# A change to a kernel

A Trainium2 kernel in raw Bass. Each change is traced through the code before it is run; then its result is given, and at the end why.

## The inputs

From the reference program:

~~~python
D_MODEL = 1024
BATCH = 1
SEQ = 512
DEPTH = 2
DEC_BATCH = 8
DEC_SEQ = 8
PAST_LEN = 4096
PAGE_SIZE = 128
N_A_LAYERS = DEPTH // 2
N_B_LAYERS = DEPTH - N_A_LAYERS
SSM_GROUP_WIDTH = 16
SSM_GROUPS = D_MODEL // SSM_GROUP_WIDTH
SSM_STATE = 64
SSM_CHUNK = 128
DT_MIN = 0.001
DT_MAX = 0.1
N_HEADS = 16
HEAD_DIM = 64
N_KV = 4
HEADS_PER_KV = N_HEADS // N_KV
N_BRANCH = 3
CMP_BLOCK = 32
CMP_STRIDE = 16
CMP_HIDDEN = 256
SEL_BLOCK = 64
N_SELECT = 16
WINDOW = 512
Q_BLOCK = 128
ATTN_SCALE = HEAD_DIM ** -0.5
FORCE_SCORE = 1e4
NEG_INF = -1e30
TINY = 1e-30
N_EXPERT_GROUPS = 4
EXPERTS_PER_GROUP = 8
N_EXPERTS = N_EXPERT_GROUPS * EXPERTS_PER_GROUP
TOP_K_IN_GROUP = 2
D_EXPERT = 256
MOE_ROW_BLOCK = 128
DEEPNORM_ALPHA = (2 * DEPTH) ** 0.25
DEEPNORM_BETA = (8 * DEPTH) ** -0.25
LN_EPS = 1e-5
kernel_name = 'yoco_s5_nsa_hmoe_step'
~~~

The reference program's inputs, by name, type and shape:

~~~text
x_prompt: float32 [1, 512, 1024]
x_sample: float32 [8, 8, 1024]
state_ssm: float32 [1, 8, 64, 64, 2]
cache_cmp_kv: float32 [320, 128, 2, 4, 64]
cache_slc_kv: float32 [320, 128, 2, 4, 64]
cache_win_kv: float32 [8, 512, 2, 4, 64]
page_table: int32 [8, 32]
a_w_in: float32 [1, 1024, 1024]
a_lambda_re: float32 [1, 64, 64]
a_lambda_im: float32 [1, 64, 64]
a_log_dt: float32 [1, 64]
a_b_re: float32 [1, 64, 64, 16]
a_b_im: float32 [1, 64, 64, 16]
a_c_re: float32 [1, 64, 16, 64]
a_c_im: float32 [1, 64, 16, 64]
a_d: float32 [1, 1024]
a_w_glu: float32 [1, 1024, 2048]
kv_w: float32 [1024, 1536]
cmp_pe: float32 [2, 32, 64]
cmp_w1: float32 [2, 2048, 256]
cmp_w2: float32 [2, 256, 64]
b_w_qg: float32 [1, 1024, 1072]
b_w_o: float32 [1, 1024, 1024]
moe_w_group: float32 [2, 1024, 4]
moe_w_expert: float32 [2, 1024, 32]
moe_w_gate_up: float32 [2, 32, 1024, 512]
moe_w_down: float32 [2, 32, 256, 1024]
ln_g: float32 [2, 2, 1024]
ln_b: float32 [2, 2, 1024]
~~~

## The kernel

This version passes the check below. Parts that the changes do not touch are left out, as marked.

~~~python
from contextlib import ExitStack
import numpy as np
import concourse.bass as bass
from concourse import mybir
F32 = mybir.dt.float32
F32R = mybir.dt.float32r
BF16 = mybir.dt.bfloat16
I32 = mybir.dt.int32
U32 = mybir.dt.uint32
ALU = mybir.AluOpType
ACT = mybir.ActivationFunctionType
AX = mybir.AxisListType.X
P = 128
# ... lines 14 to 27 left out
CMP_H = 256
# ... lines 29 to 50 left out
class Link:
    def __init__(self, eng, sem, base=0):
        self.eng, self.sem, self.n, self.count = eng, sem, base, 0
    def __call__(self, ins):
# ... lines 55 to 57 left out
        self.eng.wait_ge(self.sem, self.n)
class Scope:
# ... lines 60 to 67 left out
    def sb(self, name, shape, dt=F32):
        return self.ctx.enter_context(self.nc.sbuf_tensor(f"{self.name}_{name}", shape, dt))
    def banks(self, n=8, dt=F32):
        return [self.ctx.enter_context(self.nc.psum_tensor(f"{self.name}_bank{i}", [P, 512], dt)) for i in range(n)]
# ... lines 72 to 76 left out
    def sem(self, name):
        return Scope.handles(self.nc, [f"{self.name}_{name}"])[0]
# ... lines 79 to 101 left out
def s5_parameters(nc, A, ident, jmat, tab, x1, x2, y1, y2, R):
    with Scope(nc, "par") as s:
# ... lines 104 to 120 left out
        dve, t20_ready, bb_ready, turned, moved, jdone = (s.sem(n) for n in ("dve", "t20_ready", "bb_ready", "turned", "moved", "jdone"))
# ... lines 122 to 127 left out
        with nc.Block() as block:
# ... lines 129 to 143 left out
            def _(v):
# ... lines 145 to 196 left out
                for i in range(3):
                    v.wait_ge(turned, i + 1)
# ... lines 199 to 201 left out
                for i in range(4):
                    dst = x1 if i < 2 else y1
                    h = i % 2
                    v.wait_ge(turned, 4 + i)
# ... lines 206 to 215 left out
            def _(pe):
                pe.wait_ge(t20_ready, 1)
                for k in range(20):
                    ins = pe.transpose(bank[k // 8][:, 64 * (k % 8):64 * (k % 8) + 64],
                                       t20[:, k, :, :].rearrange("g r p -> g (r p)"), ident[0:64, 0:64])
                    if k in (7, 15, 19):
                        ins.then_inc(turned, 1)
                pe.wait_ge(bb_ready, 1)
                for which in range(2):
                    for w in range(16):
# ... lines 226 to 229 left out
                        if w % 8 == 7:
                            ins.then_inc(turned, 1)
# ... lines 232 to 235 left out
_INS = ['x_prompt', 'x_sample', 'state_ssm', 'cache_cmp_kv', 'cache_slc_kv', 'cache_win_kv', 'page_table',
        'a_w_in', 'a_lambda_re', 'a_lambda_im', 'a_log_dt', 'a_b_re', 'a_b_im', 'a_c_re', 'a_c_im', 'a_d', 'a_w_glu',
        'kv_w', 'cmp_pe', 'cmp_w1', 'cmp_w2', 'b_w_qg', 'b_w_o',
# ... lines 239 to 255 left out
class Split:
# ... lines 257 to 265 left out
    def all_used(self, eng, jobs):
        if jobs > 0:
            eng.wait_ge(self.used[0], (jobs + 1) // 2)
        if jobs > 1:
            eng.wait_ge(self.used[1], jobs // 2)
S5_TAB, S5_X1, S5_X2, S5_Y1, S5_Y2, S5_FREE = 0, 1280, 2304, 3328, 4352, 5376
GLU_W_OFF, GLU_FREE = 5376, 21760
def s5_inputs(nc, A, R, ident, u_dram):
    with Scope(nc, "inp") as s:
# ... lines 275 to 279 left out
        w_in, stored = s.sem("w_in"), s.sem("stored")
# ... lines 281 to 295 left out
        with nc.Block() as block:
            @block.sync
            def _(sp):
                for i in range(NT):
# ... lines 300 to 302 left out
                    if i == 1:
                        sp.dma_start(w[:, :, :], A["a_w_in"][0].rearrange("(k p) n -> p k n", p=P)).then_inc(w_in, 16)
# ... lines 305 to 309 left out
            def _(pe):
# ... lines 311 to 318 left out
                pe.wait_ge(w_in, 16)
# ... lines 320 to 328 left out
            def empty(eng, copy, me):
                for i in range(NT):
                    eng.wait_ge(full, 2 * i + me + 1)
                    turn_out(copy, i, me).then_inc(used[me], 1)
                for m in range(KT):
                    job = NJ + 2 * m + me
                    eng.wait_ge(full, job + 1)
                    copy(uT[:, m, half * me:half * me + half], bank[job % 8][:, 0:half]).then_inc(used[me], 1)
# ... lines 337 to 340 left out
            def _(act):
                empty(act, nc.scalar.copy, 1)
def s5_matrices(nc, A, R, ident, toep, et, o):
    with Scope(nc, "mat") as s:
# ... lines 345 to 357 left out
        with nc.Block() as block:
# ... lines 359 to 382 left out
            def _(act):
                for j in range(1, 16, 2):
                    act.wait_ge(full, j + 1)
                    nc.scalar.copy(et[:, 4 * j:4 * j + 4, :].rearrange("p g m -> p (g m)"),
# ... lines 387 to 389 left out
                for t in range(1, CH, 2):
                    nc.scalar.copy(toep[:, :, t, :], tt[:, t, :, :]).then_inc(used[1], 1)
# ... lines 392 to 422 left out
def s5_chunks(nc, A, R, toep, et, u_dram, hs):
    with Scope(nc, "chk") as s:
# ... lines 425 to 437 left out
        with nc.Block() as block:
# ... lines 439 to 456 left out
            def _(act):
                for j, (m, q, gs) in enumerate(jobs):
                    act.wait_ge(full, j + 1)
                    dst = (v_, y_)[m]
                    nc.scalar.copy(flat(dst[:, gs[0]:gs[-1] + 1, :]), bank[j % 8][:, 0:NC_ * len(gs)]).then_inc(used, 1)
# ... lines 462 to 482 left out
def s5_scan(nc, R, jmat, hs, ho):
    with Scope(nc, "scan") as s:
# ... lines 485 to 491 left out
        dve, turned, gs_ready, rho_ready, pooled = (s.sem(n) for n in ("dve", "turned", "gs_ready", "rho_ready", "pooled"))
        h_read = s.sem("h_read")
        Q = 8
        with nc.Block() as block:
            @block.tensor
            def _(pe):
                for q in range(8):
                    pe.matmul(bank[q][:, :], jmat[:, :], v_[:, Q * q:Q * q + Q, 0:NCP], start=True, stop=True).then_inc(turned, 1)
                for q in range(8):
                    pe.wait_ge(gs_ready, q + 1)
                    pe.matmul(bank[q][:, :], jmat[:, :], t_[:, Q * q:Q * q + Q, :], start=True, stop=True).then_inc(turned, 1)
                pe.wait_ge(h_read, 1)
                pe.matmul(bank[0][:, :], jmat[:, :], hs.rearrange("p b g -> p (b g)"), start=True, stop=True).then_inc(turned, 1)
# ... lines 505 to 512 left out
            def _(v):
                link = Link(v, dve)
                link(v.tensor_tensor(g_, v_[:, :, 0:NCP], cos_, ALU.mult))
                for q in range(8):
                    g8 = slice(Q * q, Q * q + Q)
                    v.wait_ge(turned, q + 1)
# ... lines 519 to 528 left out
                for q in range(8):
                    g8 = slice(Q * q, Q * q + Q)
                    v.wait_ge(turned, 9 + q)
# ... lines 532 to 536 left out
                v.wait_ge(turned, 17)
# ... lines 538 to 581 left out
def glu(nc, A, R, x, u_dram, y_dram, w_in):
    with Scope(nc, "glu") as s:
# ... lines 584 to 594 left out
        with nc.Block() as block:
# ... lines 596 to 634 left out
            def _(pe):
                pe.wait_ge(g_ready, KT)
                pe.wait_ge(w_in, 32)
# ... lines 638 to 648 left out
def layer_norm(nc, A, R, name, layer, which, ident, x, outs=None, x_dram=None, turn=True, weights=None):
    with Scope(nc, name) as s:
# ... lines 651 to 659 left out
        with nc.Block() as block:
# ... lines 661 to 714 left out
            def _(act):
# ... lines 716 to 720 left out
                for i, (t0, n) in enumerate(TILES):
                    for h in range(2):
                        j = 2 * i + h
                        act.wait_ge(full, j + 1)
                        nc.scalar.copy(xT[:, 4 * h:4 * h + 4, t0:t0 + n],
# ... lines 726 to 740 left out
        be, more = R(BE_OFF, NMORE, dt=I32), R(MORE_OFF, 1, dt=I32)
# ... lines 742 to 891 left out
        self.A, self.layer = A, layer
# ... lines 893 to 906 left out
        A, layer = self.A, self.layer
# ... lines 908 to 911 left out
def experts(nc, R, name, ident, weights, x_dram, y_rows):
    with Scope(nc, name) as s:
# ... lines 914 to 930 left out
        idx_ready, x_turned, xT_ready, gu_done, sg_ready, h_ready, h_turned, hT_ready, dn_done, y0_ready, y1_ready = (
            s.sem(n) for n in ("idx_ready", "x_turned", "xT_ready", "gu_done", "sg_ready", "h_ready", "h_turned", "hT_ready",
                               "dn_done", "y0_ready", "y1_ready"))
        TURNS = NPAIR // 2
        def pairs(eng, body, last=False):
            for q in range(2):
                body(0, q)
            with eng.Fori(1, TURNS - last) as i:
# ... lines 939 to 943 left out
        def after(eng, sem, n):
            if not isinstance(n, int) or n > 0:
                eng.wait_ge(sem, n)
        with nc.Block() as block:
# ... lines 948 to 959 left out
            def _(pool):
                def gather(i, q):
                    j = 2 * i + q
                    after(pool, x_turned, j - 1)
                    pool.tensor_copy(idx[q][:, 0:1], rt[:, bass.ds(j, 1)]).then_inc(idx_ready, 1)
                    pool.wait_ge(idx_ready, j + 1)
# ... lines 966 to 1040 left out
            def _(act):
                def body(i, q):
# ... lines 1043 to 1048 left out
                    nc.scalar.copy(hT[q].rearrange("p k t -> p (k t)"), BH[:, 0:2 * P]).then_inc(hT_ready, 1)
                    act.wait_ge(dn_done, j + 1)
                    after(act, y_out[q], 16 * i)
                    nc.scalar.copy(y[q][:, 512:D], BY[1][:, :]).then_inc(y1_ready, 1)
# ... lines 1053 to 1058 left out
def more_experts(nc, A, R, name, layer, ident, weights, x_dram, y_rows):
    with Scope(nc, name) as s:
        rt_more = R(RT_MORE_OFF, NMORE, dt=I32, np_=RB)
        be, more = R(BE_OFF, NMORE, dt=I32), R(MORE_OFF, 1, dt=I32)
# ... lines 1063 to 1071 left out
        w_in, x_in, y_out, gather_go, idx_ready, x_turned, xT_ready, gu_done, sg_ready, h_ready, h_turned, hT_ready, dn_done, y_ready = (
            s.sem(n) for n in ("w_in", "x_in", "y_out", "gather_go", "idx_ready", "x_turned", "xT_ready", "gu_done", "sg_ready",
                               "h_ready", "h_turned", "hT_ready", "dn_done", "y_ready"))
        own_wait = s.sem("own_wait")
        def if_more(eng, first, body):
            n = eng.value_load(more[0:1, 0:1], min_val=0, max_val=NMORE)
            with eng.If(n > 0):
                body(0, True)
                with eng.Fori(1, NMORE) as b:
# ... lines 1081 to 1083 left out
        with nc.Block() as block:
            @block.sync
            def _(sp):
                def load(b, first):
# ... lines 1088 to 1090 left out
                    sp.dma_start(weights.gate_up[0][0], A["moe_w_gate_up"][layer, bass.ds(e, 1)].rearrange("o (k p) n -> p (o k) n", p=P)).then_inc(w_in, 16)
                    sp.dma_start(weights.down[0][0], A["moe_w_down"][layer, bass.ds(e, 1)].rearrange("o (k p) n -> p (o k) n", p=P)).then_inc(w_in, 16)
# ... lines 1093 to 1096 left out
            def _(pool):
                def gather(b, first):
                    if not first:
                        pool.wait_ge(x_turned, b)
                    pool.tensor_copy(idx[:, 0:1], rt_more[:, bass.ds(b, 1)]).then_inc(idx_ready, 1)
                    pool.wait_ge(idx_ready, b + 1)
# ... lines 1103 to 1107 left out
            def _(pe):
                def body(b, first):
# ... lines 1110 to 1116 left out
                    pe.wait_ge(w_in, 32 * b + 32)
# ... lines 1118 to 1159 left out
            def _(act):
                def body(b, first):
# ... lines 1162 to 1168 left out
                    nc.scalar.copy(hT.rearrange("p k t -> p (k t)"), BH[:, 0:2 * RB]).then_inc(hT_ready, 1)
# ... lines 1170 to 1195 left out
HR = 4096
# ... lines 1197 to 1219 left out
                v.wait_ge(made, 1)
                link(v.tensor_scalar(p8[:, :], pi[:, :], 7, None, ALU.bitwise_and))
                link(v.tensor_scalar(p32[:, :], pi[:, :], 31, None, ALU.bitwise_and))
                link(v.tensor_copy(f8[:, :], p8[:, :]))
                link(v.tensor_copy(f32_[:, :], p32[:, :]))
                v.wait_ge(p_in, 16 * 20)
                link(v.tensor_scalar(part[:, 0:1], f8[:, :], 2.0, None, ALU.mult))
                link(v.tensor_scalar(part[:, 1:2], part[:, 0:1], 1.0, None, ALU.add))
                for i in range(2):
                    v.tensor_scalar(idx_cmp[:, :].rearrange("p (b s h) -> p b s h", s=2, h=2)[:, :, i, :],
                                    raw1[:, :].rearrange("p (b h) -> p b h", h=2), 16.0, part[:, i:i + 1], ALU.mult, ALU.add)
                link(v.tensor_scalar(idx_slc[:, :], raw2[:, :], 32.0, f32_[:, 0:1], ALU.mult, ALU.add))
def compress_cache(nc, A, ident, idx_cmp, pe_bias, ck_dram, cv_dram, spare_rows):
    with Scope(nc, "cc") as s:
        raw = Region(s.sb("raw", [P, 4 * HR]))(0, 2, 2, HR)
        w1 = raw[:, 1].rearrange("p h (j t c) -> p (h j) t c", j=1, t=16)
        w1_hi, w1_lo = s.sb("w1_hi", [P, 2, 16, CMP_H], F32R), s.sb("w1_lo", [P, 2, 16, CMP_H], F32R)
        NR = 4
        hi, lo = s.sb("hi", [P, NR, NKV, 258], F32R), s.sb("lo", [P, NR, NKV, 258], F32R)
        hid = [s.sb(f"hid{i}", [P, 2, 2, 256]) for i in range(2)]
        w2 = s.sb("w2", [P, 2, 2, HD])
        peT = s.sb("peT", [P, 2, 16])
        ck, cv = s.sb("ck", [P, 2, 256]), s.sb("cv", [P, 2, 256])
        idx = s.sb("idx", [P, 4], I32)
        zero, zero_pair = s.sb("zero", [RB, D]), s.sb("zero_pair", [P, 2])
        bank = s.banks()
        BT, BM, BO = bank[0:2], bank[3:7], bank[7]
        names = ("w_in", "w2_in", "idx_ready", "turned", "hi_moved", "lo_moved", "mm_done", "hid_ready", "out_done", "out_moved", "pb",
                 "zeroed", "w_hi", "w_split", "gather_go", "own_wait", "spare_zeroed", "spare_out")
        (w_in, w2_in, idx_ready, turned, hi_moved, lo_moved, mm_done, hid_ready, out_done, out_moved, pb,
         zeroed, w_hi, w_split, gather_go, own_wait, spare_zeroed, spare_out) = (s.sem(n) for n in names)
        raw_in = [s.sem(f"raw_in{i}") for i in range(4)]
        stored = [s.sem(f"stored{i}") for i in range(2)]
        cache = A["cache_cmp_kv"].rearrange("n (i s) k g d -> (n i) (s k g d)", s=8)
        AHEAD = NR - 1
        with nc.Block() as block:
            @block.gpsimd
            def _(pool):
                def gather(b, first=False):
                    for i in range(4):
                        if not first:
                            pool.wait_ge(raw_in[i], 16 * b)
                    col = idx_cmp[:, 0:4] if first else idx_cmp[:, bass.ds(4 * b, 4)]
                    pool.tensor_copy(idx[:, :], col).then_inc(idx_ready, 1)
                    pool.wait_ge(idx_ready, b + 1)
                    for part in range(2):
                        if first and part == 1:
                            pool.wait_ge(w_split, 1)
                        if not first:
                            pool.wait_ge(turned, 32 * b - 8 + 8 * part)
                            pool.sem_inc(gather_go, 1)
                        for h in range(2):
# ... lines 1272 to 1286 stand in the diff
                with sp.Fori(0, DEC_B) as b:
                    sp.wait_ge(out_moved, 4 * b + 2)
                    sp.dma_start(ck_dram[bass.ds(b, 1)].rearrange("o p n -> p (o n)"), ck[:, :, :].rearrange("p a n -> p (a n)")).then_inc(stored[0], 16)
                    sp.wait_ge(out_moved, 4 * b + 4)
                    sp.dma_start(cv_dram[bass.ds(b, 1)].rearrange("o p n -> p (o n)"), cv[:, :, :].rearrange("p a n -> p (a n)")).then_inc(stored[1], 16)
                for i in range(2):
                    sp.wait_ge(stored[i], 16 * DEC_B)
# ... lines 1294 to 1302 stand in the diff
                                            peT[:, kv, t:t + 1], start=(t == 0), stop=(t == 15))
                ins.then_inc(pb, 1)
                def turn(kv, unit, st, sample):
                    job = 16 * unit + st
                    if st % 8 == 0:
                        for h in range(2):
                            pe.wait_ge(raw_in[2 * (st // 8) + h], 16 * sample + 16)
                    if not (isinstance(job, int) and job < 2):
                        pe.wait_ge(lo_moved, job - 1)
                    pe.sem_inc(own_wait, 1)
                    for gp in range(2):
                        for h in range(2):
                            o = 512 * (st % 8) + 256 * kv + P * gp
                            ins = pe.transpose(BT[st % 2][:, 256 * gp + P * h:256 * gp + P * h + P],
                                               raw[:, st // 8, h, o:o + P], ident[:, :])
                    ins.then_inc(turned, 1)
                def output(kv, unit, gp, first=False):
                    pe.wait_ge(hid_ready, 4 * unit + 2 * gp + 2)
                    if not first:
                        pe.wait_ge(out_moved, 2 * unit + gp)
                    for g2 in range(2):
                        if kv == 0:
                            for m in range(2):
                                ins = pe.matmul(BO[64 * g2:64 * g2 + 64, 0:255], w2[:, kv, m, :],
                                                hid[gp][:, m, g2, 0:255], start=(m == 0), stop=(m == 1))
# ... lines 1328 to 1334 left out
                    ins.then_inc(out_done, 1)
                def product(kv, b, first=False, last=False):
                    unit = 2 * b + kv
                    for sp_ in range(8):
                        pe.wait_ge(lo_moved, 16 * unit + 2 * sp_ + 2)
                        r = sp_ % NR
                        nxt = sp_ + AHEAD
                        for n in range(4):
                            gp, m = n // 2, n % 2
                            if sp_ == 0 and not first:
                                pe.wait_ge(hid_ready, 4 * unit + n - 3)
# ... lines 1346 to 1352 left out
                            if sp_ == 7:
                                ins.then_inc(mm_done, 1)
# ... lines 1355 to 1381 left out
            def _(act):
                def move_hi(unit, st):
                    act.wait_ge(turned, 16 * unit + st + 1)
                    for g2 in range(2):
                        ins = nc.scalar.copy(place_of(hi, g2, st), turned_rows(g2, st))
                    ins.then_inc(hi_moved, 1)
                def unit(u, kv, first=False, last=False):
                    steps = next_steps(u, kv, last)
                    for sp_ in range(8):
                        nxt = steps(sp_)
                        for n in range(4):
                            if sp_ == 7:
                                gp, m = n // 2, n % 2
                                act.wait_ge(mm_done, 4 * u + n + 1)
                                if not first:
                                    act.wait_ge(out_done, 2 * u + gp - 1)
                                nc.scalar.activation(hid[gp][:, m, :, 0:255], BM[n][:, :].rearrange("p (a c) -> p a c", a=2)[:, :, 0:255],
                                                     ACT.Gelu_apprx_tanh, bias=pe_bias[:, 2 * kv + m:2 * kv + m + 1]).then_inc(hid_ready, 1)
# ... lines 1400 to 1403 left out
                act.wait_ge(pb, 1)
                nc.scalar.copy(pe_bias[:, :], BO[:, 0:4]).then_inc(pb, 1)
                act.wait_ge(pb, 2)
# ... lines 1407 to 1414 left out
            def _(v):
                def move_lo(unit, st):
                    v.wait_ge(hi_moved, 16 * unit + st + 1)
                    for g2 in range(2):
                        ins = v.tensor_tensor(place_of(lo, g2, st), turned_rows(g2, st), place_of(hi, g2, st), ALU.subtract)
                    ins.then_inc(lo_moved, 1)
                def out(u, kv, gp, b, first=False):
                    v.wait_ge(out_done, 2 * u + gp + 1)
                    if gp == 0 and not first:
                        v.wait_ge(stored[kv], 16 * b)
                    if kv == 0:
                        ins = v.tensor_copy(ck[:, gp, 0:255], BO[:, 0:255])
                    else:
                        for h in range(2):
                            c = P - h
                            ins = v.tensor_copy(cv[0:c, h, P * gp:P * gp + P], BO[0:c, P * h:P * h + P])
                    ins.then_inc(out_moved, 1)
                def unit(b, kv, before=None, last=False):
                    u = 2 * b + kv
                    steps = next_steps(u, kv, last)
                    for sp_ in range(8):
                        nxt = steps(sp_)
                        if nxt:
                            move_lo(*nxt[0])
                        if sp_ < 2 and before is not None:
                            out(u - 1, 1 - kv, sp_, before[0], before[1])
                        if nxt:
                            move_lo(*nxt[1])
                v.memset(zero[:, :], 0.0).then_inc(spare_zeroed, 1)
                v.memset(zero_pair[:, :], 0.0).then_inc(spare_zeroed, 1)
                v.wait_ge(spare_zeroed, 2)
                v.memset(ck[:, :, 255:256], 0.0)
                v.tensor_copy(hi[:, :, :, 256:258], bc(zero_pair[:, :].unsqueeze(1).unsqueeze(1), [P, NR, NKV, 2]))
# ... lines 1448 to 1454 stand in the diff
                v.tensor_tensor(w1_lo[:, :, :, :], w1, w1_hi[:, :, :, :], ALU.subtract).then_inc(w_split, 1)
                for st in range(2 * AHEAD):
                    move_lo(0, st)
                v.wait_ge(pb, 2)
                unit(0, 0)
                unit(0, 1, (0, True))
                unit(1, 0, (0, True))
                unit(1, 1, (1, False))
                with v.Fori(2, DEC_B - 1) as b:
                    unit(b, 0, (b - 1, False))
                    unit(b, 1, (b, False))
                b = DEC_B - 1
                unit(b, 0, (b - 1, False))
                unit(b, 1, (b, False), last=True)
                for gp in range(2):
                    out(2 * b + 1, 1, gp, b)
KV_OFF = 9728
Q_OFF = KV_OFF + NT * 1536
GT_OFF = Q_OFF + 8 * TOK
A_FREE = GT_OFF + NT * 48 + 16
def projections(nc, A, R, outs, gate_dram):
    with Scope(nc, "proj") as s:
        xT = R(XT_OFF, KT, TOK)
        kv, q = R(KV_OFF, NT, 3, 512), R(Q_OFF, 8, TOK)
# ... lines 1479 to 1490 left out
        with nc.Block() as block:
# ... lines 1492 to 1543 left out
            def empty(eng, copy, me):
                for j in range(me, NKVJ, 2):
                    br, i = j // NT, j % NT
                    n = TILES[i][1]
                    eng.wait_ge(full, j + 1)
                    copy(kv[0:n, i, br, :], bank[j % 8][0:n, :]).then_inc(used[me], 1)
                for j in range(NKVJ + (NKVJ + me) % 2, NKVJ + 16, 2):
                    m, h = (j - NKVJ) // 2, (j - NKVJ) % 2
                    eng.wait_ge(full, j + 1)
                    copy(q[:, m, half * h:half * h + half], bank[j % 8][:, 0:half]).then_inc(used[me], 1)
# ... lines 1554 to 1557 left out
            def _(act):
                empty(act, nc.scalar.copy, 1)
# ... lines 1560 to 1563 left out
def compress_prompt(nc, A, R, ident, pe_bias, rows, ckp, cvp):
    with Scope(nc, "cp") as s:
# ... lines 1566 to 1568 left out
        w1 = R(A_FREE + 2 * HR + 2048, 2, 16, CMP_H)
# ... lines 1570 to 1572 left out
        raw_in, w_in, turned, moved_a, moved_v, mm_done, hid_ready, out_done, dve = (
            s.sem(n) for n in ("raw_in", "w_in", "turned", "moved_a", "moved_v", "mm_done", "hid_ready", "out_done", "dve"))
        with nc.Block() as block:
            @block.sync
            def _(sp):
                sp.dma_start(raw, rows[0].rearrange("(n s) k g d -> n (s k g d)", s=16)).then_inc(raw_in, 16)
                sp.dma_start(w1, A["cmp_w1"].rearrange("k (t p) h -> p k t h", p=P)).then_inc(w_in, 16)
                sp.dma_start(w2, A["cmp_w2"].rearrange("k (m p) d -> p k m d", p=P)).then_inc(w_in, 16)
            @block.tensor
            def _(pe):
                pe.wait_ge(raw_in, 16)
                for kv in range(2):
                    for q in range(2):
# ... lines 1586 to 1590 left out
                        ins.then_inc(turned, 1)
                pe.wait_ge(w_in, 32)
                pe.wait_ge(moved_a, 64)
                pe.wait_ge(moved_v, 64)
                for kv in range(2):
                    for m in range(2):
                        for t in range(16):
                            sh = 1 if t >= 8 else 0
                            ins = pe.matmul(bank[4 + 2 * kv + m][:, 0:NKV * 31], w1[:, kv, t, P * m:P * m + P],
                                            xt[:, kv, t % 8, :, sh:sh + 31], start=(t == 0), stop=(t == 15))
                        ins.then_inc(mm_done, 1)
                pe.wait_ge(hid_ready, 4)
# ... lines 1603 to 1610 left out
                ins.then_inc(out_done, 1)
            def move(eng, copy, sem_, g2):
                for kv in range(2):
                    for q in range(2):
                        eng.wait_ge(turned, 2 * kv + q + 1)
                        for st in range(8 * q, 8 * q + 8):
                            for gp in range(2):
                                c = 64 * (st % 8) + NS * gp
                                copy(xt[64 * (st % 2):64 * (st % 2) + 64, kv, st // 2, 2 * gp + g2, :],
                                     bank[2 * kv + q][64 * g2:64 * g2 + 64, c:c + NS]).then_inc(sem_, 1)
            @block.scalar
            def _(act):
                move(act, nc.scalar.copy, moved_a, 0)
                for kv in range(2):
                    for m in range(2):
                        act.wait_ge(mm_done, 2 * kv + m + 1)
                        nc.scalar.activation(hid[:, kv, m, :, 0:31], bank[4 + 2 * kv + m][:, 0:NKV * 31].rearrange("p (g c) -> p g c", g=NKV),
                                             ACT.Gelu_apprx_tanh, bias=pe_bias[:, 2 * kv + m:2 * kv + m + 1]).then_inc(hid_ready, 1)
            @block.vector
            def _(v):
                move(v, v.tensor_copy, moved_v, 1)
                v.wait_ge(out_done, 1)
# ... lines 1633 to 1669 left out
                link(v.tensor_scalar(cid[:, :], pi[:, :], 103, None, ALU.bitwise_and))
                link(v.tensor_copy(qf[:, :], qi[:, :]))
                link(v.tensor_copy(gl[:, :], cid[:, :]))
                link(v.tensor_scalar(hsum, qf[:, :], gl[:, 0:1], None, ALU.is_equal))
                link(v.memset(forced, 0.0))
                link(v.memset(forced[:, 0:1], 1e4))
                link(v.memset(forced[:, 64:65], 1e4))
def prompt_attention(nc, A, R, ident, ckp, cvp, cm, cma, cm01, kt_s, oT):
    with Scope(nc, "pa") as s:
        kv, q = R(KV_OFF, NT, 3, 512), R(Q_OFF, 8, TOK)
        gates = R(GT_OFF, NT, 16, 3)
        kt = R(A_FREE, 2, 2, SEQ)
        p_ = [R(A_FREE + 2048 + 1024 * i, 2, 512) for i in range(2)]
        pT = [R(A_FREE + 4096 + 1024 * i, 2, 512) for i in range(2)]
        o = R(A_FREE + 6144, 4, NH, HD)
        mx, cf = R(A_FREE + 10240, 2, 2), R(A_FREE + 10248, 2, 2)
        NSUM = 5
        sm = R(A_FREE + 13104, NSUM, 2)
        ob = R(A_FREE + 10256, 2, 2, HD)
        pc = R(A_FREE + 10512, NH, 32)
        pcT = R(A_FREE + 11024, NH, P)
        mc, sc = R(A_FREE + 13072, NH), R(A_FREE + 13088, NH)
        psS = [s.ctx.enter_context(nc.psum_tensor(f"pa_s{i}", [P, 2, 512], F32)) for i in range(2)]
        psT = [s.ctx.enter_context(nc.psum_tensor(f"pa_t{i}", [P, 512], F32)) for i in range(2)]
# ... lines 1694 to 1701 stand in the diff
        with nc.Block() as block:
            @block.tensor
            def _(pe):
                for j in range(4):
                    br, gp = j // 2, j % 2
                    for i in range(4):
                        ins = pe.transpose(psS[j // 2][:, j % 2, P * i:P * i + P], kv[:, i, 1 + br, P * gp:P * gp + P], ident[:, :])
                    ins.then_inc(k_turned, 1)
                for j in range(4):
                    br, gp = j // 2, j % 2
                    ins = pe.transpose(psO[0][:, 64 * j:64 * j + 64], kv[0:64, 4, 1 + br, P * gp:P * gp + P], ident[0:64, 0:64])
                ins.then_inc(k_turned, 1)
                for i in range(4):
                    if i == 0:
                        pe.wait_ge(k_moved, 5)
                    else:
                        pe.wait_ge(c_exp_in, i)
                    for m in range(8):
                        for g2 in range(2):
                            r = slice(64 * g2, 64 * g2 + 64)
                            ins = pe.matmul(psS[0][:, g2, 32 * m:32 * m + 31], q[r, m, P * i:P * i + P], ckp[r, m // 4, 0:31],
                                            start=True, stop=True)
                    ins.then_inc(s_done, 1)
                    pe.wait_ge(c_ready, i + 1)
                    for j in range(4):
                        if 4 * i + j >= 2:
                            pe.wait_ge(c_moved, 4 * i + j - 1)
                        for n in range(4):
                            ins = pe.transpose(psT[j % 2][0:31, P * n:P * n + P], pc[:, 4 * j + n, 0:31], ident[:, :])
                        ins.then_inc(c_turned, 1)
                    pe.wait_ge(c_moved, 4 * i + 4)
                    if i >= 1:
                        pe.wait_ge(c_gated, i)
                    for h in range(NH):
                        ins = pe.matmul(psO[h // 8][:, HD * (h % 8):HD * (h % 8) + HD], pcT[0:31, h, :],
                                        cvp[0:31, HD * (h // HPK):HD * (h // HPK) + HD], start=True, stop=True)
                    ins.then_inc(c_out, 1)
                def scores(u):
                    br, i, m, g2 = units[u]
                    r = slice(64 * g2, 64 * g2 + 64)
                    if u >= 2:
                        pe.wait_ge(p_ready, 2 * (u - 1))
                    n = P * (i + 1)
                    for e in range(2):
                        ins = pe.matmul(psS[u % 2][:, e, 0:n], q[r, m + e, P * i:P * i + P], kt[r, br, m // 4, 0:n], start=True, stop=True)
                    ins.then_inc(s_full, 1)
                def turn_p(u):
# ... lines 1749 to 1756 stand in the diff
                def outputs(u):
                    br, i, m, g2 = units[u]
                    g = 2 * (m // 4) + g2
# ... lines 1760 to 1766 stand in the diff
                    ins.then_inc(o_full, 1)
                pe.wait_ge(c_exp_in, 4)
                pe.wait_ge(c_gated, 4)
                scores(0)
                scores(1)
                for u in range(len(units)):
                    turn_p(u)
                    if u + 2 < len(units):
                        scores(u + 2)
                    outputs(u)
                pe.wait_ge(o_used, len(units))
                for i in range(4):
                    for h in range(2):
                        j = 2 * i + h
                        if j >= 2:
                            pe.wait_ge(o_moved, j - 1)
                        for k in range(4):
                            a = P * (4 * h + k)
# ... lines 1785 to 1797 stand in the diff
                    act.wait_ge(c_exp_in, i + 1)
                    nc.scalar.activation(pc[:, :, 0:31], pc[:, :, 0:31], ACT.Exp, scale=SCALE).then_inc(c_exp, 1)
                for u, (br, i, m, g2) in enumerate(units):
                    n = P * (i + 1)
                    act.wait_ge(max_ready, u + 1)
                    if u >= 2:
                        act.wait_ge(t_full, 2 * u - 2)
                    for e in range(2):
# ... lines 1806 to 1813 stand in the diff
                                   psT[j % 2][:, :].rearrange("p (k t) -> p k t", k=4)).then_inc(o_moved, 1)
            @block.vector
            def _(v):
                link = Link(v, dve)
                for j in range(4):
                    v.wait_ge(k_turned, j + 1)
                    v.tensor_copy(kt[:, j // 2, j % 2, :], psS[j // 2][:, j % 2, :]).then_inc(k_moved, 1)
                v.wait_ge(k_turned, 5)
                v.tensor_copy(kt_s.rearrange("p a b t -> p (a b t)"), psO[0][:, 0:256]).then_inc(k_moved, 1)
                for i in range(4):
                    v.wait_ge(s_done, i + 1)
                    if i >= 1:
                        v.wait_ge(c_turned, 4 * i)
                    for gp in range(2):
                        for g2 in range(2):
                            h = head(4 * gp, g2)
                            s31 = psS[0][:, g2, 0:256].rearrange("p (h c) -> p h c", h=8)[:, 4 * gp:4 * gp + 4, 0:31]
                            ins = v.tensor_tensor(pc[:, h:h + 4, 0:31], s31, bc(cma[:, i, :].unsqueeze(1), [P, 4, 31]), ALU.add)
                    link(ins)
                    link(v.tensor_reduce(mc, pc[:, :, 0:31], AX, ALU.max))
                    v.tensor_tensor(pc[:, :, 0:31], pc[:, :, 0:31], bc(mc.unsqueeze(2), [P, NH, 31]), ALU.subtract).then_inc(c_exp_in, 1)
                    v.wait_ge(c_exp, i + 1)
                    link(v.tensor_tensor(pc[:, :, 0:31], pc[:, :, 0:31], bc(cm01[:, i, :].unsqueeze(1), [P, NH, 31]), ALU.mult))
                    v.engine_nop().then_inc(c_ready, 1)
# ... lines 1838 to 1841 left out
                    for j in range(4):
# ... lines 1843 to 1845 left out
                        v.tensor_copy(pcT[0:31, 4 * j:4 * j + 4, :], psT[j % 2][0:31, :].rearrange("p (h t) -> p h t", h=4)).then_inc(c_moved, 1)
                    v.wait_ge(c_out, i + 1)
                    for h in range(2):
                        ins = v.tensor_tensor(o[:, i, 8 * h:8 * h + 8, :], psO[h][:, :].rearrange("p (h d) -> p h d", h=8),
                                              bc(sc[:, 8 * h:8 * h + 8].unsqueeze(2), [P, 8, HD]), ALU.mult)
                    ins.then_inc(c_gated, 1)
                v.wait_ge(c_gated, 4)
                def merge(u):
                    br, i, m, g2 = units[u]
                    h = head(m, g2)
                    v.wait_ge(p_ready, 2 * u + 2)
                    link(v.reciprocal(cf[:, u % 2, :], sm[:, u % NSUM, :]))
                    link(v.tensor_tensor(cf[:, u % 2, :], cf[:, u % 2, :], gates[:, i, h:h + 2, 1 + br], ALU.mult))
                    v.wait_ge(o_full, u + 1)
                    link(v.tensor_tensor(ob[:, u % 2], psO[u % 2][:, 0:2 * HD].rearrange("p (e d) -> p e d", e=2),
                                         bc(cf[:, u % 2, :].unsqueeze(2), [P, 2, HD]), ALU.mult))
                    v.tensor_tensor(o[:, i, h:h + 2, :], o[:, i, h:h + 2, :], ob[:, u % 2], ALU.add).then_inc(o_used, 1)
                def prepare(u):
                    br, i, m, g2 = units[u]
                    n = P * (i + 1)
                    v.wait_ge(s_full, u + 1)
                    diag = psS[u % 2][:, :, P * i:n]
                    link(v.tensor_tensor(diag, diag, bc(cm.unsqueeze(1), [P, 2, P]), ALU.add))
                    if u >= 2:
                        v.wait_ge(p_ready, 2 * u - 2)
                    link(v.tensor_reduce(mx[:, u % 2, :], psS[u % 2][:, :, 0:n], AX, ALU.max))
                    v.tensor_scalar(mx[:, u % 2, :], mx[:, u % 2, :], -SCALE, None, ALU.mult).then_inc(max_ready, 1)
# ... lines 1873 to 1878 stand in the diff
OT_OFF = KV_OFF
KV4_OFF = KV_OFF + 4 * 1536
QBD_OFF = XT_OFF + 1680
S_FREE = Q_OFF
def sample_queries(nc, R, gate_dram, gs):
    with Scope(nc, "sq") as s:
        q, qbd = R(Q_OFF, 8, TOK), R(QBD_OFF, DEC_B, 2, P)
        zeroed, done, g_in = s.sem("zeroed"), s.sem("done"), s.sem("g_in")
        with nc.Block() as block:
            @block.gpsimd
            def _(pool):
                pool.memset(qbd, 0.0).then_inc(zeroed, 1)
            @block.vector
            def _(v):
                v.wait_ge(zeroed, 1)
                for g in range(NKV):
                    gp, g2 = g // 2, g % 2
                    r = slice(64 * g2, 64 * g2 + 64)
                    dst = qbd[r, :, gp, 32 * g:32 * g + 32].rearrange("p b (n l) -> p b n l", n=HPK)
                    src = q[r, 4 * gp:4 * gp + 4, SEQ:TOK].rearrange("p n (b l) -> p b n l", b=DEC_B)
                    v.tensor_copy(dst, src).then_inc(done, 1)
            @block.sync
            def _(sp):
                for b in range(DEC_B):
# ... lines 1903 to 1905 left out
def sample_attention(nc, A, R, ident, idx_slc, ck_dram, cv_dram, kt_s, nmask, wmask, hsum, forced, gs, oT):
    with Scope(nc, "sa") as s:
# ... lines 1908 to 1931 left out
        psK, psS, psT, O0, O1 = bank[0:2], bank[2:4], bank[4:6], bank[6], bank[7]
        names = ("idx_ready", "gather_go", "win_in", "ck_in", "cv_in", "dve", "qb_ready", "c_full", "cmax_ready", "c_exp", "p4_ready",
                 "hs_full", "k_turned", "k_moved_v", "k_moved_a", "s_full", "s_moved", "max_ready", "e_ready", "pn_ready",
                 "t_full", "t_moved_v", "t_moved_a", "v_done", "ob_ready", "ob_turned", "pad_ready", "own_wait")
        (idx_ready, gather_go, win_in, ck_in, cv_in, dve, qb_ready, c_full, cmax_ready, c_exp, p4_ready, hs_full, k_turned, k_moved_v,
         k_moved_a, s_full, s_moved, max_ready, e_ready, pn_ready, t_full, t_moved_v, t_moved_a, v_done, ob_ready,
# ... lines 1938 to 1942 left out
        def samples(eng, body):
            body(0, True)
            with eng.Fori(1, DEC_B) as b:
# ... lines 1946 to 1950 left out
        with nc.Block() as block:
            @block.gpsimd
            def _(pool):
                def body(b, first):
# ... lines 1955 to 1957 left out
                    pool.tensor_copy(idx, at_b(idx_slc, b, NJ)).then_inc(idx_ready, 1)
                    pool.wait_ge(idx_ready, b + 1)
# ... lines 1960 to 1981 left out
            def _(pe):
                def body(b, first):
# ... lines 1984 to 1992 left out
                    def scores(j):
# ... lines 1994 to 1999 left out
                        ins.then_inc(s_full, 1)
# ... lines 2001 to 2020 left out
                    def turn_p(n):
# ... lines 2022 to 2032 left out
                        for r in range(4):
                            if q == 0 and r >= 2:
                                o = (OLD, WIN + 512)[r - 2]
                                ins = pe.transpose(psT[n % 2][0:64, P * r:P * r + P], sc[:, o:o + 64], ident[:, :])
# ... lines 2037 to 2039 left out
                            ins = pe.transpose(psT[n % 2][:, P * r:P * r + P], src, ident[:, :])
                        ins.then_inc(t_full, 1)
# ... lines 2042 to 2073 left out
            def _(act):
                def body(b, first):
                    def move_k(j):
                        act.wait_ge(k_turned, 18 * b + 2 * j + 2)
                        if not (first and j < 2):
                            act.wait_ge(s_full, 9 * b + j - 1)
                        nc.scalar.copy(turned_k(j)[:, 1, :], psK[1][:, :]).then_inc(k_moved_a, 1)
# ... lines 2081 to 2086 left out
                    def exp(j):
                        act.wait_ge(max_ready, 2 * b + 1 if j < NJ else 2 * b + 2)
# ... lines 2089 to 2092 left out
                    def move_p(n):
                        act.wait_ge(t_full, NO * b + n + 1)
                        if n >= 2 or not first:
                            act.wait_ge(v_done, NO * b + n - 1)
                        if ORDER[n] == 0:
                            nc.scalar.copy(ptn[:, 0:256], psT[1][:, 0:256])
                            nc.scalar.copy(ptn[0:64, 256:512], psT[1][0:64, 256:512]).then_inc(t_moved_a, 1)
                        else:
                            nc.scalar.copy(pt[1], psT[1][:, :]).then_inc(t_moved_a, 1)
# ... lines 2102 to 2111 left out
            def _(v):
                NL = 24
                def body(b, first):
                    link = Link(v, dve, NL * b)
                    if not first:
                        v.wait_ge(s_full, 9 * b)
                    v.tensor_copy(qb.rearrange("p a n -> p (a n)"),
                                  (qbd[:, 0:1] if first else qbd[:, bass.ds(b, 1)]).rearrange("p o a n -> p (o a n)")).then_inc(qb_ready, 1)
                    def move_k(j):
                        v.wait_ge(k_turned, 18 * b + 2 * j + 1)
                        if not (first and j < 2):
                            v.wait_ge(s_full, 9 * b + j - 1)
# ... lines 2124 to 2146 left out
                    if not first:
                        v.wait_ge(t_full, NO * b)
# ... lines 2149 to 2152 left out
                    for j in range(8):
                        v.wait_ge(s_full, 9 * b + j + 1)
# ... lines 2155 to 2164 left out
                    v.tensor_scalar(mxs[:, 1:2], mxs[:, 1:2], -SCALE, None, ALU.mult).then_inc(max_ready, 1)
                    v.wait_ge(s_full, 9 * b + 9)
# ... lines 2167 to 2171 left out
                    v.tensor_scalar(mxs[:, 2:3], mxs[:, 2:3], -SCALE, None, ALU.mult).then_inc(max_ready, 1)
                    for n in range(0, NO, 2):
                        v.wait_ge(t_full, NO * b + n + 1)
                        if n >= 2 or not first:
                            v.wait_ge(v_done, NO * b + n - 1)
                        v.tensor_copy(pt[0], psT[0][:, :]).then_inc(t_moved_v, 1)
# ... lines 2178 to 2210 left out
def attention_out(nc, A, R, x, oT):
    with Scope(nc, "ao") as s:
        w = R(A_FREE, KT, D)
        bank = s.banks()
        w_in, full, used = s.sem("w_in"), s.sem("full"), s.sem("used")
        with nc.Block() as block:
            @block.sync
            def _(sp):
                sp.dma_start(w, A["b_w_o"][0].rearrange("(k p) n -> p k n", p=P)).then_inc(w_in, 16)
            @block.tensor
            def _(pe):
                pe.wait_ge(w_in, 16)
# ... lines 2223 to 2290 left out
    projections(nc, A, R, [O[n] for n in ("p_cmp", "p_slc", "p_win", "s_cmp", "s_slc", "s_win")], gate_dram)
# ... lines 2292 to 2315 left out
    arrays, A, O = {}, {}, {}
# ... lines 2317 to 2319 left out
        A[n] = nc.dram_tensor(f"in_{n}", a.shape, _mybir.dt.from_np(a.dtype), kind="ExternalInput").ap()
# ... lines 2321 to 2330 left out
~~~

## The check

Each version is built for the chip and then run in the instruction-level simulator with its race detector on. The run must end, and the outputs must be finite and agree with the reference within bounds. A version can fail by a data race, a semaphore race, a deadlock, NaN or inf, wrong values, a read of memory that it has not written, or a refusal by the build. The simulator fills memory that was never written with NaN and refuses most reads of bytes that still belong to an earlier tile. The race detector takes semaphore waits and drains, with what follows from them, as order. Queue order serves between TensorE's matmuls and transposes, except in the row-tile case below; on another engine it does not order a compute instruction's write after an earlier compute instruction's read, whatever the distance. It also counts as data races, when nothing orders them, two engines on one PSUM bank and 32-partition quadrant, reads included; two matmuls from different row tiles of one tiling mode into one bank and quadrant; and two Pool instructions in which different Q7 cores both read or both write the same 16 partitions, the cores being counted from each operand's start partition. A wait on an engine's compute instruction covers its earlier compute instructions. Most reads of SBUF or PSUM bytes last written under another tensor's name are refused, padding included.

## Change 1, to the kernel above

~~~diff
--- before.py
+++ after.py
@@ -1272,15 +1272,16 @@
                             i = 2 * part + h
                             pool.indirect_dma_start(out=raw[:, part, h, :], out_offset=None, in_=cache,
                                                     in_offset=bass.IndirectOffsetOnAxis(ap=idx[:, i:i + 1], axis=0)).then_inc(raw_in[i], 16)
-                pool.wait_ge(w_in, 16)
+                pool.wait_ge(w_in, 32)
                 gather(0, True)
                 with pool.Fori(1, DEC_B) as b:
                     gather(b)
             @block.sync
             def _(sp):
-                sp.dma_start(w1, A["cmp_w1"].rearrange("k (t p) h -> p k t h", p=P)).then_inc(w_in, 16)
                 sp.dma_start(w2[:, :, :, :], A["cmp_w2"].rearrange("k (m p) d -> p k m d", p=P)).then_inc(w2_in, 16)
                 sp.dma_start(peT[:, :, :], A["cmp_pe"]).then_inc(w2_in, 16)
+                for kv in range(2):
+                    sp.dma_start(w1[:, kv], A["cmp_w1"].rearrange("k (t p) h -> p k t h", p=P)[:, kv]).then_inc(w_in, 16)
                 sp.wait_ge(spare_zeroed, 1)
                 sp.wait_ge(raw_in[3], 16)
                 sp.dma_start(spare_rows.rearrange("(b r) n -> r b n", r=RB), bc(zero[:, :].unsqueeze(1), [RB, NMORE, D])).then_inc(spare_out, 16)
@@ -1294,9 +1295,9 @@
                 sp.wait_ge(spare_out, 16)
             @block.tensor
             def _(pe):
-                pe.wait_ge(w_in, 16)
                 pe.wait_ge(w2_in, 32)
                 for kv in range(2):
+                    pe.wait_ge(w_in, 16 * kv + 16)
                     for m in range(2):
                         for t in range(16):
                             ins = pe.matmul(BO[:, 2 * kv + m:2 * kv + m + 1], w1[:, kv, t, P * m:P * m + P],
@@ -1448,7 +1449,7 @@
                 v.tensor_copy(lo[:, :, :, 256:258], bc(zero_pair[:, :].unsqueeze(1).unsqueeze(1), [P, NR, NKV, 2]))
                 v.memset(cv[96:P, 1, :], 0.0).then_inc(zeroed, 1)
                 v.wait_ge(zeroed, 1)
-                v.wait_ge(w_in, 16)
+                v.wait_ge(w_in, 32)
                 v.tensor_copy(w1_hi[:, :, :, :], w1).then_inc(w_hi, 1)
                 v.wait_ge(w_hi, 1)
                 v.wait_ge(pb, 1)
@@ -1694,8 +1695,9 @@
         psO = [s.ctx.enter_context(nc.psum_tensor(f"pa_o{i}", [P, 512], F32)) for i in range(2)]
         dve, k_turned, k_moved, s_done, c_exp_in, c_exp, c_ready, c_turned, c_moved, c_out, c_gated = (
             s.sem(n) for n in ("dve", "k_turned", "k_moved", "s_done", "c_exp_in", "c_exp", "c_ready", "c_turned", "c_moved", "c_out", "c_gated"))
-        s_full, max_ready, p_ready, t_full, t_used, o_full, o_used, o_turned, o_moved = (
-            s.sem(n) for n in ("s_full", "max_ready", "p_ready", "t_full", "t_used", "o_full", "o_used", "o_turned", "o_moved"))
+        s_full, max_ready, p_ready, t_full, o_full, o_used, o_turned, o_moved = (
+            s.sem(n) for n in ("s_full", "max_ready", "p_ready", "t_full", "o_full", "o_used", "o_turned", "o_moved"))
+        t_used = [s.sem("t_used_act"), s.sem("t_used_dve")]
         units = [(br, i, m, g2) for i in range(4) for br in range(2) for m in range(0, 8, 2) for g2 in range(2)]
         def head(m, g2):
             return (2 * (m // 4) + g2) * HPK + m % 4
@@ -1749,8 +1751,8 @@
                     br, i, m, g2 = units[u]
                     pe.wait_ge(p_ready, 2 * u + 2)
                     for e in range(2):
-                        if 2 * u + e >= 2:
-                            pe.wait_ge(t_used, 2 * u + e - 1)
+                        if u >= 1:
+                            pe.wait_ge(t_used[e], u)
                         for k in range(i + 1):
                             ins = pe.transpose(psT[e][:, P * k:P * k + P], p_[u % 2][:, e, P * k:P * k + P], ident[:, :])
                         ins.then_inc(t_full, 1)
@@ -1760,7 +1762,7 @@
                     if u >= 2:
                         pe.wait_ge(o_used, u - 1)
                     for e in range(2):
-                        pe.wait_ge(t_used, 2 * u + e + 1)
+                        pe.wait_ge(t_used[e], u + 1)
                         for k in range(i + 1):
                             ins = pe.matmul(psO[u % 2][:, HD * e:HD * e + HD], pT[u % 2][:, e, P * k:P * k + P],
                                             kv[:, k, 1 + br, 256 + HD * g:256 + HD * g + HD], start=(k == 0), stop=(k == i))
@@ -1785,13 +1787,12 @@
                             ins = pe.transpose(psT[j % 2][:, P * k:P * k + P],
                                                o[:, i].rearrange("p h d -> p (h d)")[:, a:a + P], ident[:, :])
                         ins.then_inc(o_turned, 1)
-            def turned_out(act, u):
+            def turned_out(eng, copy, u, e):
                 n = P * (units[u][1] + 1)
-                for e in range(2):
-                    act.wait_ge(t_full, 2 * u + e + 1)
-                    if u >= 2:
-                        act.wait_ge(o_full, u - 1)
-                    nc.scalar.copy(pT[u % 2][:, e, 0:n], psT[e][:, 0:n]).then_inc(t_used, 1)
+                eng.wait_ge(t_full, 2 * u + e + 1)
+                if u >= 2:
+                    eng.wait_ge(o_full, u - 1)
+                copy(pT[u % 2][:, e, 0:n], psT[e][:, 0:n]).then_inc(t_used[e], 1)
             @block.scalar
             def _(act):
                 for i in range(4):
@@ -1806,8 +1807,8 @@
                         nc.scalar.activation(p_[u % 2][:, e, 0:n], psS[u % 2][:, e, 0:n], ACT.Exp, bias=mx[:, u % 2, e:e + 1],
                                              scale=SCALE, accum_out=sm[:, u % NSUM, e:e + 1]).then_inc(p_ready, 1)
                     if u >= 1:
-                        turned_out(act, u - 1)
-                turned_out(act, len(units) - 1)
+                        turned_out(act, nc.scalar.copy, u - 1, 0)
+                turned_out(act, nc.scalar.copy, len(units) - 1, 0)
                 for j in range(8):
                     act.wait_ge(o_turned, j + 1)
                     nc.scalar.copy(oT[:, 4 * (j % 2):4 * (j % 2) + 4, P * (j // 2):P * (j // 2) + P],
@@ -1873,6 +1874,7 @@
                 prepare(0)
                 prepare(1)
                 for u in range(len(units)):
+                    turned_out(v, v.tensor_copy, u, 1)
                     if u + 2 < len(units):
                         prepare(u + 2)
                     merge(u)
~~~

### Trace

1. Hunks in order.
   - Pool in `compress_cache`: `w_in` wait 16→32.
   - Sync: one DMA into `w1` becomes two, `w1[:, 0]` and `w1[:, 1]`, each adding 16 to `w_in`. Both are now issued after the `w2` and `peT` loads (`w2_in`).
   - Tensor: the single `w_in` wait 16 becomes `pe.wait_ge(w_in, 16 * kv + 16)` inside the kv loop.
   - Vector: `w_in` wait 16→32 before the `w1_hi` copy.
   - `prompt_attention`: `t_used` becomes two semaphores, Act for e=0 and DVE for e=1.
   - `turn_p`/`outputs`: waits become `t_used[e]` at `u` and `u + 1`.
   - `turned_out` handles one e on a given engine. Act calls it with e=0, the vector loop calls it with e=1 before `prepare(u + 2)`.

2. Shapes of the split load. `w1` is `raw[:, 1]` viewed as [P, 2, 16, 256]. `w1[:, kv]` is [P, 16, 256] and the source slice `[:, kv]` is p, t, h = [128, 16, 256]. The halves are disjoint, `raw[:, 1, 0]` and `raw[:, 1, 1]`. Partitions come from dim 0. The operands are legal.

3. Who waits on `w_in`, and for what? The total is 2 × 16 = 32. Pool and Vector wait for 32, which only the full increments of both DMAs can reach. Those two are sound. Pool's part-1 gather into `raw[:, 1]` still waits for `w_split`, after the vector reads.

4. PE, kv=0: `pe.wait_ge(w2_in, 32)` then `pe.wait_ge(w_in, 16)`, then matmuls read `w1[:, 0, t, ...]`. Is 16 met only by the first DMA? Sync issues `w1[:, 0]` and `w1[:, 1]` back to back in `for kv in range(2)`, with no wait between them. Both are in flight on one semaphore. The Trainium skill's DMA page states that a DMA's 16 is a count of engines that finish independently, that completion is not FIFO per issuing engine, and that with two in-flight DMAs sharing a semaphore the lower wait can pass before the earlier one has landed. For example, 10 increments from the first and 6 from the second give 16 while six engines' shares of `w1[:, 0]` are missing.

5. Could the earlier wait order it? `w2_in` ≥ 32 covers only `w2` and `peT`, which were issued before the `w1` loads. It says nothing of either half. No other PE wait stands between it and the read. The value 16 is therefore a wait that different increments can meet.

6. Is this a pattern that the passing code already has? Its comparable waits take the whole count: `w2_in` 32 after two DMAs, `compress_prompt`'s `w_in` 32 after two, `p_in` at 16 * 20. `raw_in[i]` is four separate semaphores, with Pool waiting for `16 * b` on each before the next increment, and `stored` is split in two. The wait at 16 with 32 in flight is new. For kv=1 the value 32 is unambiguous.

7. `turn_p`, first trips. u=0: no `t_used` wait; the transposes go to `psT[0]` and `psT[1]`, `t_full` 1 and 2. Earlier reads of `psT` are vector `c_moved` copies; PE has waited `c_moved` 16. u=1: `t_used[0]` ≥ 1 and `t_used[1]` ≥ 1, meaning Act and DVE have emptied unit 0. u=31 waits 31 on each. Each semaphore has one incrementing engine with increments in order, so these waits have a single meaning.

8. `turned_out` on DVE, u=0: `t_full` ≥ 2, then `psT[1]` → `pT[0][:, 1]`, `t_used[1]`=1. u=2: also `o_full` ≥ 1, so outputs(0) has finished reading `pT[0]`. PE `outputs(u)` waits both `t_used[e]` ≥ u+1 before reading. Act and DVE read different banks and write different halves of `pT`. A vector copy from PSUM to SBUF in fp32 is legal.

9. Can the new order deadlock? DVE does prepare(0), prepare(1), then turned_out(0,1), needing `p_ready` 2 from Act's exp(0), which needs `max_ready` 1: given. PE then does scores(2) (`p_ready` 2), then outputs(0) waits `t_used[0]` ≥ 1. Act does exp(1) first, with `max_ready` 2 given, then turned_out(0). DVE prepare(2) needs `s_full` 3, issued before outputs(0), then merge(0) waits `o_full` 1. In a middle trip u=10: exp(11) needs `max_ready` 12, from prepare(11) in trip 9. turned_out(10,1) needs `o_full` 9, which merge(8) already saw. Last trip u=31: Act's trailing turned_out(31) needs `t_full` 63 and `o_full` 30, both reached. No cycle.

10. Other reuse. `sm[u % 5]`: exp(u) follows prepare(u) in trip u−2, after merge(u−3), so the merge(u−5) read is covered. `mx` reuse still waits `p_ready`. At the end `pe.wait_ge(o_used, 32)` precedes the `psT` output transposes, and DVE's `psT[1]` reads come before merge(31); Act's `psT[0]` reads were covered by `t_used[0]` ≥ 32 in outputs(31). This half is clean.

11. Weighing. The prompt-attention split holds up. The weight-load split leaves PE waiting at 16 on a semaphore that two unordered DMAs raise together, and that is present on every schedule as far as order goes. The consequence could be an unordered read of `w1[:, 0]` as well, but the ambiguous wait is met before that read. The forecast is a semaphore race on `w_in` in `compress_cache`.

Verdict before the run: it fails with a semaphore race (chance of passing: 6 in 100).

### Result

The version failed with a semaphore race.

~~~text
SemaphoreRace: PE (I-237) waits for semaphore $105 cc_w_in >= 16, which can be met by SP (I-204) (incremented it to 16) and also by SP (I-205) (incremented it to 32): on hardware the wait may pass after either.
~~~

## Trying a fix

Step 4 found this fault. PE I-237 waits for `cc_w_in` >= 16, while SP I-204 (to 16) and I-205 (to 32), likely the two `w1` halves, both raise it. Each half needs its own semaphore; a single wait at 32 would give up the early start on kv 0.

~~~diff
--- before.py
+++ after.py
@@ -1251,4 +1251,5 @@
         raw_in = [s.sem(f"raw_in{i}") for i in range(4)]
         stored = [s.sem(f"stored{i}") for i in range(2)]
+        w1_in = [w_in, s.sem("w_in1")]
         cache = A["cache_cmp_kv"].rearrange("n (i s) k g d -> (n i) (s k g d)", s=8)
         AHEAD = NR - 1
@@ -1273,5 +1274,6 @@
                             pool.indirect_dma_start(out=raw[:, part, h, :], out_offset=None, in_=cache,
                                                     in_offset=bass.IndirectOffsetOnAxis(ap=idx[:, i:i + 1], axis=0)).then_inc(raw_in[i], 16)
-                pool.wait_ge(w_in, 32)
+                for kv in range(2):
+                    pool.wait_ge(w1_in[kv], 16)
                 gather(0, True)
                 with pool.Fori(1, DEC_B) as b:
@@ -1282,5 +1284,5 @@
                 sp.dma_start(peT[:, :, :], A["cmp_pe"]).then_inc(w2_in, 16)
                 for kv in range(2):
-                    sp.dma_start(w1[:, kv], A["cmp_w1"].rearrange("k (t p) h -> p k t h", p=P)[:, kv]).then_inc(w_in, 16)
+                    sp.dma_start(w1[:, kv], A["cmp_w1"].rearrange("k (t p) h -> p k t h", p=P)[:, kv]).then_inc(w1_in[kv], 16)
                 sp.wait_ge(spare_zeroed, 1)
                 sp.wait_ge(raw_in[3], 16)
@@ -1298,5 +1300,5 @@
                 pe.wait_ge(w2_in, 32)
                 for kv in range(2):
-                    pe.wait_ge(w_in, 16 * kv + 16)
+                    pe.wait_ge(w1_in[kv], 16)
                     for m in range(2):
                         for t in range(16):
@@ -1450,5 +1452,6 @@
                 v.memset(cv[96:P, 1, :], 0.0).then_inc(zeroed, 1)
                 v.wait_ge(zeroed, 1)
-                v.wait_ge(w_in, 32)
+                for kv in range(2):
+                    v.wait_ge(w1_in[kv], 16)
                 v.tensor_copy(w1_hi[:, :, :, :], w1).then_inc(w_hi, 1)
                 v.wait_ge(w_hi, 1)
~~~

Each semaphore in `w1_in` is raised by one DMA only, so 16 on it means that half has landed. PE waits for the half that it reads, and Pool and Vector wait for both. The patch costs one more semaphore, and a left-out line of `compress_cache` might still use `w_in` with 32, which would now hang; neither is likely. The attention split, retraced through its bank reuse and its waits, shows no second fault. Chance of passing: 91 in 100.

The patched version passed the check.

The run confirms that one semaphore per half of `w1` closes the race. The risk of a left-out wait for `w_in` at 32 was empty: change 1 left those lines as they were, and in the passing kernel before it the one load took `w_in` to 16 only, so such a wait would have hung there. The patch cures the fault: PE still starts on kv 0 without waiting for the second half. It gives up nothing of the change beyond one more semaphore. No hunk was tested alone, and the patched version was not run on a chip.

## Why change 1 failed

Where several DMAs raise one semaphore, an increment that a wait does not count is safe only when ordered after the wait or after the increments that it counts; the second load's is neither. The rule comes from the race detector; the Trainium skill's DMA page has the hazard behind it, that with two in-flight DMAs sharing a semaphore the lower wait can pass before the earlier one has landed. Before the change one load raised `w_in`, so 16 was its whole count. A chip would be exposed too: PE could read `w1[:, 0]` before all of it has landed and form a wrong `pe_bias`.

The trace in hindsight. The forecast was right. Step 4 decided it, by asking which DMAs can fill the first 16, and step 5 closed the escape through `w2_in`.

A miscount runs through three steps. `units` has 4 × 2 × 4 × 2 = 64 entries.
- Step 7, "u=31 waits 31 on each": the last `turn_p` is u=63 and waits 63.
- Step 9, "Last trip u=31" with "`t_full` 63 and `o_full` 30": it is u=63, with 127 and 62.
- Step 10, "`pe.wait_ge(o_used, 32)`", "merge(31)" and "`t_used[0]` ≥ 32 in outputs(31)": they are 64, merge(63), and 64 in outputs(63).

The conclusions of these steps survive the recount, and the patched version keeps that code unchanged.

To carry over. When one DMA is split into several that are in flight together on one semaphore, check each wait below the full total. It is safe only if the increments that it does not count are ordered after it or after those that it counts, since an intermediate count does not show which piece landed. Otherwise give each piece its own semaphore, or wait for the full total.
